# A change to a kernel

A Trainium2 kernel in Tile for eight cores. Each change is traced through the code before it is run; then its result is given, and at the end why.

## The inputs

From the reference program:

~~~python
D_MODEL = 2048
BATCH = 1
SEQ = 512
DEPTH = 1
GRID_W = 64
R_HEADS = 16
R_HEAD_DIM = 64
R_WIDTH = R_HEADS * R_HEAD_DIM
DECAY_LORA = 64
ICLR_LORA = 64
A_Q_HEADS = 16
A_KV_HEADS = 4
A_HEAD_DIM = 64
A_GROUP = A_Q_HEADS // A_KV_HEADS
A_WIDTH = A_Q_HEADS * A_HEAD_DIM
A_KV_WIDTH = A_KV_HEADS * A_HEAD_DIM
AXIS_DIM = A_HEAD_DIM // 2
Q_BLOCK = 128
ROPE_THETA = 10000.0
N_BRANCHES = 2
NORM_EPS = 1e-6
GN_EPS = 64e-5
SHIFT_SIZES = (R_WIDTH, R_WIDTH, R_WIDTH, 2 * DECAY_LORA, 2 * ICLR_LORA)
SHIFT_WIDTH = 3 * R_WIDTH + 2 * DECAY_LORA + 2 * ICLR_LORA
REST_SIZES = (R_WIDTH, A_WIDTH, A_KV_WIDTH, A_KV_WIDTH, A_WIDTH, N_BRANCHES * D_MODEL)
D_IN = SHIFT_WIDTH + 2 * R_WIDTH // 2 * 1 + 2 * A_WIDTH + 2 * A_KV_WIDTH + N_BRANCHES * D_MODEL - R_WIDTH + R_WIDTH // 1 * 0
kernel_name = "hybrid_rwkv7_axial_gqa_gated_block"
_first_inputs = setup_float32
_narrow_inputs = setup_float32
~~~

The reference program's inputs, by name, type and shape, before any split over the cores:

~~~text
x: bfloat16 [1, 512, 2048]
norm_g: bfloat16 [1, 2048]
w_in: bfloat16 [1, 2048, 11008]
shift_mu: bfloat16 [1, 2, 3328]
w0: bfloat16 [1, 2, 1024]
w_up: bfloat16 [1, 2, 64, 1024]
a0: bfloat16 [1, 2, 1024]
a_up: bfloat16 [1, 2, 64, 1024]
k_k: bfloat16 [1, 1024]
k_a: bfloat16 [1, 1024]
r_k: bfloat16 [1, 1024]
gn_w: bfloat16 [1, 1024]
gn_b: bfloat16 [1, 1024]
q_norm_g: bfloat16 [1, 64]
k_norm_g: bfloat16 [1, 64]
w_branch_rwkv: bfloat16 [1, 1024, 2048]
w_branch_attn: bfloat16 [1, 1024, 2048]
w_out: bfloat16 [1, 2048, 2048]
final_norm_g: bfloat16 [2048]
~~~

## The kernel

This version passes the check below. Parts that the changes do not touch are left out, as marked.

~~~python
from contextlib import ExitStack
import numpy as np
import ml_dtypes
import concourse.bass as bass
import concourse.tile as tile
from concourse import mybir
from concourse.masks import make_identity
BF = mybir.dt.bfloat16
F32 = mybir.dt.float32
ACT = mybir.ActivationFunctionType
ALU = mybir.AluOpType
AX = mybir.AxisListType
ALL = ("core_a", "core_b", "hbm")
GROUPS = [list(range(8))]
T, D, KT = 512, 2048, 16
NC4 = 12
KDEC = float(np.exp(-0.5))
def input_shard_spec():
    return {
        "w0": (None, None, ALL),
        "w_up": (None, None, None, ALL),
        "a0": (None, None, ALL),
        "a_up": (None, None, None, ALL),
        "k_k": (None, ALL),
        "k_a": (None, ALL),
        "r_k": (None, ALL),
        "gn_w": (None, ALL),
        "gn_b": (None, ALL),
        "w_branch_rwkv": (None, None, ALL),
        "w_branch_attn": (None, None, ALL),
        "w_out": (None, None, ALL),
        "final_norm_g": (ALL,),
    }
def _constants():
    p = np.arange(128)
    ident = np.eye(128)
    blockones = (p[:, None] // 64 == p[None, :] // 64).astype(np.float64)
    center = ident - blockones / 64.0
    perm = np.zeros((128, 128))
    for i in range(64):
        perm[2 * i + 1, 2 * i] = -1.0
        perm[2 * i, 2 * i + 1] = 1.0
    low = (p[:, None] < 64).astype(np.float64)
    dup = low * (p[:, None] == p[None, :] % 64)
    dperm = np.concatenate([perm[:, 0:64], perm[:, 0:64]], axis=1) * low
    ones64 = low * np.ones((128, 128))
    q = p % 64
    f = np.arange(64)
    masks = []
    for d in range(2):
        before = (q[:, None] < f[None, :]) if d == 0 else (q[:, None] > f[None, :])
        upto = before | (q[:, None] == f[None, :])
        after = (q[:, None] > f[None, :]) if d == 0 else (q[:, None] < f[None, :])
        masks += [-1.0 * before, 1.0 * upto, -1.0 * after]
    eye = (q[:, None] == f[None, :]).astype(np.float64)
    cb = np.concatenate([ident, blockones, center, perm, dup, dperm, ones64] + masks + [eye], axis=1)
    t = np.arange(T)
    freqs = 10000.0 ** (-np.arange(0, 32, 2, dtype=np.float64) / 32.0)
    ang = np.concatenate([(t // 64)[:, None] * freqs, (t % 64)[:, None] * freqs], axis=1)
    pair = q // 2
    cs = np.concatenate([np.cos(ang)[:, pair].T, np.sin(ang)[:, pair].T], axis=1)
    return cb.astype(ml_dtypes.bfloat16), cs.astype(np.float32)
def kernel(tc, ins, outs):
    nc = tc.nc
    V, A, G, PE, SP = nc.vector, nc.scalar, nc.gpsimd, nc.tensor, nc.sync
    x, w_in, out = ins["x"], ins["w_in"], outs[0]
    pid = nc.partition_id()
    cb_np, cs_np = _constants()
    cb_d = nc.inline_tensor(cb_np, name="cbt")
    cs_d = nc.inline_tensor(cs_np, name="cst")
    stack = ExitStack()
    with stack:
        sb = stack.enter_context(tc.sbuf_pool(name="sb", bufs=1))
        mmp = stack.enter_context(tc.psum_pool(name="mm", bufs=2))
        axp = stack.enter_context(tc.psum_pool(name="aux", bufs=4))
        atp = stack.enter_context(tc.psum_pool(name="atp", bufs=2))
        def S(shape, name, dt=BF, tag=None, bufs=None):
            if tag is None:
                return sb.tile(shape, dt, name=name)
            return sb.tile(shape, dt, name=name, tag=tag, bufs=bufs)
        def aux(shape, dt=F32):
            return axp.tile(shape, dt, name="aux", tag="aux")
        def mmt():
            return mmp.tile([128, T], F32, name="mm", tag="mm")
        def att(shape, dt=F32):
            return atp.tile(shape, dt, name="att", tag="att")
        xt = [S([128, D], f"x{i}", tag="c4", bufs=NC4) for i in range(4)]
        prow_g = S([16, 128], "prow_g")
        prow = S([21, 128], "prow")
        mu = ins["shift_mu"]
        ident0 = S([128, 128], "ident0")
        make_identity(nc, ident0[:])
        ET = mybir.EngineType
        phase1 = ExitStack()
        phase1.enter_context(tc.manual_schedule(engines={ET.SP, ET.PE, ET.Activation, ET.DVE}))
        A.preload_act_table_set("natural_log_exp_and_others")
        def after(bi, other):
            tc.add_manual_dep(bi.ins, other.ins.name, mybir.DependencyInfo(
                mybir.DependencyClass.Sync, mybir.DependencyReason.DATA), reason="dma order")
        def ldx(i):
            SP.dma_start(out=xt[i][:], in_=x[0, i * 128:(i + 1) * 128, :])
        def ldmu(i):
            m3 = mu[0, i, 0:3072].rearrange("(j r c) -> j r c", j=3, r=8)
            SP.dma_start(out=prow[3 * i:3 * i + 3, :], in_=m3[:, bass.ds(pid, 1), :].rearrange("j r c -> j (r c)"))
            SP.dma_start(out=prow[6 + 2 * i:8 + 2 * i, :], in_=mu[0, i, 3072:3328].rearrange("(j c) -> j c", j=2))
        ldx(0)
        SP.dma_start(out=prow_g[:], in_=ins["norm_g"][0, :].rearrange("(a p) -> a p", p=128))
        ldx(1)
        ldmu(0)
        ldx(2)
        ldmu(1)
        ldx(3)
        SP.dma_start(out=prow[10:12, :], in_=ins["w0"][0])
        SP.dma_start(out=prow[12:14, :], in_=ins["a0"][0])
        for i, nm in enumerate(["k_k", "k_a", "r_k", "gn_w", "gn_b"]):
            SP.dma_start(out=prow[14 + i:15 + i, :], in_=ins[nm][0:1, :])
        for j, nm in enumerate(["q_norm_g", "k_norm_g"]):
            SP.dma_start(out=prow[19 + j:20 + j, :].rearrange("o (e c) -> o e c", e=2),
                         in_=ins[nm][0:1, :].unsqueeze(1).to_broadcast([1, 2, 64]))
        junk = S([128, 1024], "junk", tag="f2", bufs=9)
        junk2 = S([128, 1024], "junk2", tag="f2", bufs=9)
        gate = [None]
        def loadw(name, parts, eng=SP):
            n = sum(c for _, c in parts)
            t = S([128, KT, n], name, tag="c4", bufs=NC4)
            o = 0
            for col, c in parts:
                bi = eng.dma_start(out=t[:, :, o:o + c],
                                   in_=w_in[0, :, bass.ds(col, c)].rearrange("(k p) c -> p k c", p=128))
                if gate[0] is not None:
                    after(bi, gate[0])
                o += c
            return t
        def load2(name, rows, nk=KT):
            ts = []
            for i in range(nk // 8):
                t = S([128, 8, 256], f"{name}{i}", tag="c4", bufs=NC4)
                bi = SP.dma_start(out=t[:], in_=rows[i * 1024:(i + 1) * 1024].rearrange("(k p) c -> p k c", p=128))
                if gate[0] is not None:
                    after(bi, gate[0])
                ts.append(t)
            return ts
        w_lora = load2("w_lora", w_in[0, :, 3072:3328])
        w_k = loadw("w_k", [(pid * 128 + 1024, 128)])
        upw = S([128, 2, 128], "upw")
        SP.dma_start(out=upw[:, 0, :], in_=ins["w_up"][0].rearrange("d r c -> (d r) c"))
        SP.dma_start(out=upw[:, 1, :], in_=ins["a_up"][0].rearrange("d r c -> (d r) c"))
        w_r = loadw("w_r", [(pid * 128, 128)])
        cb = S([128, cb_np.shape[1]], "cb")
        SP.dma_start(out=cb[:], in_=cb_d[:, :])
        ident, blockones, center, perm = (cb[:, i * 128:(i + 1) * 128] for i in range(4))
        dup, dperm, ones64 = (cb[0:64, i * 128:(i + 1) * 128] for i in range(4, 7))
        m0 = 7 * 128
        maskT = [cb[:, m0 + 192 * d: m0 + 192 * d + 128] for d in range(2)]
        maskN = [cb[:, m0 + 192 * d + 128: m0 + 192 * d + 192] for d in range(2)]
        eye = cb[:, m0 + 384: m0 + 448]
        w_v = loadw("w_v", [(pid * 128 + 2048, 128)])
        epsx = S([128, 1], "epsx", F32)
        V.memset(epsx[:], 1e-6)
        epsgn = S([128, 1], "epsgn", F32)
        V.memset(epsgn[:], 64e-5)
        ln220 = S([128, 1], "ln220", F32)
        V.memset(ln220[:], float(10.0 * np.log(2.0)))
        gT = S([128, 16], "gT", F32)
        pg = aux([128, 16], BF)
        PE.transpose(pg[:], prow_g[:], ident0[0:16, 0:16])
        V.tensor_copy(gT[:], pg[:])
        PADC = 2
        hT = S([128, KT, T + 2 * PADC], "hT", tag="hT", bufs=1)
        G.memset(hT[:, :, 0:PADC], 0.0)
        G.memset(hT[:, :, T + PADC:], 0.0)
        ssx = S([128, 4, 2], "ssx", F32)
        rsx = S([128, 4], "rsx", F32)
        dg = S([128, 4, 128], "dg")
        def stats(i):
            A.activation(junk[:], xt[i][:, 0:1024], ACT.Square, accum_out=ssx[:, i, 0:1])
            V.scalar_tensor_tensor(junk2[:], xt[i][:, 1024:2048], 1.0, xt[i][:, 1024:2048], ALU.mult, ALU.mult, accum_out=ssx[:, i, 1:2])
            V.tensor_tensor(rsx[:, i:i + 1], ssx[:, i, 0:1], ssx[:, i, 1:2], ALU.add)
            A.activation(rsx[:, i:i + 1], rsx[:, i:i + 1], ACT.Ln, scale=1.0 / D, bias=epsx[:])
            A.activation(rsx[:, i:i + 1], rsx[:, i:i + 1], ACT.Exp, scale=-0.5)
            V.tensor_scalar(dg[:, i, :], ident0[:], rsx[:, i:i + 1], None, ALU.mult)
        stats(0)
        for i in range(4):
            lo = PADC + i * 128
            pts = []
            for g in range(4):
                if i % 2 == 0:
                    pt = aux([128, 4, 128])
                else:
                    pt = (mmt() if g < 2 else att([128, T]))[:].rearrange("p (k t) -> p k t", k=4)
                pts.append(pt)
                for k4 in range(4):
                    k = g * 4 + k4
                    PE.matmul(pt[:, k4, :], xt[i][:, k * 128:(k + 1) * 128], dg[:, i, :], start=True, stop=True)
            if i < 3:
                stats(i + 1)
            for g in range(4):
                nv = (4, 4, 2, 0)[g]
                if nv:
                    V.tensor_tensor(hT[:, g * 4:g * 4 + nv, lo:lo + 128], pts[g][:, 0:nv, :],
                                    gT[:, g * 4:g * 4 + nv].unsqueeze(2).to_broadcast([128, nv, 128]), ALU.mult)
                for k4 in range(nv, 4):
                    k = g * 4 + k4
                    A.activation(hT[:, k, lo:lo + 128], pts[g][:, k4, :], ACT.Copy, scale=gT[:, k:k + 1])
        def proj(ps, w, lo, n, c0_=0, cn=128):
            for k in range(KT):
                PE.matmul(ps, w[:, k, c0_:c0_ + cn] if not isinstance(w, list) else w[k // 8][:, k % 8, c0_:c0_ + cn], hT[:, k, PADC + lo:PADC + lo + n], start=(k == 0), stop=(k == KT - 1))
        par = S([128, 21], "par", F32)
        pp = att([128, 22], BF)
        PE.transpose(pp[:, 0:21], prow[:], ident0[0:21, 0:21])
        V.tensor_copy(par[:], pp[:, 0:21])
        def pc(i):
            return par[:, i:i + 1]
        c0 = S([128, 5], "c0", F32)
        V.tensor_tensor(c0[:, 0:3], par[:, 0:3], par[:, 3:6], ALU.add)
        V.tensor_tensor(c0[:, 3:5], par[:, 6:8], par[:, 8:10], ALU.add)
        V.tensor_scalar(c0[:], c0[:], -1.0, 1.0, ALU.mult, ALU.add)
        half = S([128, 6], "half", F32)
        V.tensor_scalar(half[:, 0:4], par[:, 10:14], 0.5, None, ALU.mult)
        V.tensor_scalar(half[:, 4:5], pc(15), 0.5, None, ALU.mult)
        V.tensor_scalar(half[:, 5:6], pc(15), -0.5, 1.0, ALU.mult, ALU.add)
        qg8 = S([128, 1], "qg8", F32)
        V.tensor_scalar(qg8[:], pc(19), 0.125, None, ALU.mult)
        ps_l = aux([128, 2, 66])
        for j in range(2):
            for k in range(KT):
                PE.matmul(ps_l[:, j, :], w_lora[k // 8][:, k % 8, 128 * j:128 * j + 128], hT[:, k, bass.ds(pid * 64 + (PADC - 1), 66)],
                          start=(k == 0), stop=(k == KT - 1))
        lsh = S([128, 2, 64], "lsh", F32)
        lown = S([128, 2, 64], "lown")
        for j in range(2):
            A.activation(lsh[:, j, :], ps_l[:, j, 1:65], ACT.Copy, scale=c0[:, 3 + j:4 + j])
            V.scalar_tensor_tensor(lsh[:, j, :], ps_l[:, j, 0:64], pc(6 + j), lsh[:, j, :], ALU.mult, ALU.add)
            dst = lsh if j == 0 else lown
            V.scalar_tensor_tensor(dst[:, j, :], ps_l[:, j, 2:66], pc(8 + j), lsh[:, j, :], ALU.mult, ALU.add)
        A.activation(lown[:, 0, :], lsh[:, 0, :], ACT.Tanh)
        lall = S([128, 8, 128], "lall")
        oa_all = S([128, 8, T], "oa_all")
        PAT = "R p f -> S p R f"
        with tc.collective(replica_groups=GROUPS, shared_outs=[lall[:], oa_all[:]], sems=2) as cc1:
            cc1.remote_dma_broadcast_einops(lall[:], lown[:].rearrange("p j t -> p (j t)"), remote_sem=cc1.sems[0], repeat=PAT)
            cc1.wait_inc(cc1.sems[0], 16, acquire=[lall[:]])
        smask = [S([128, T], f"smask{d}") for d in range(2)]
        for d in range(2):
            G.memset(smask[d][:], 1.0)
            edge = 0 if d == 0 else 63
            G.memset(smask[d][:].rearrange("p (n t) -> p n t", t=64)[:, :, edge:edge + 1], 0.0)
        sh = [S([128, T], f"sh{j}", F32, tag="f2", bufs=9) for j in range(3)]
        shb = [S([128, T], f"shb{j}") for j in range(3)]
        rb, kb, vb = shb
        v3 = lambda t: t[:].rearrange("p (n t) -> p n t", t=64)
        def shift(j, ps):
            A.activation(sh[j][:], ps[:], ACT.Copy, scale=c0[:, j:j + 1])
            V.scalar_tensor_tensor(sh[j][:, 1:T], ps[:, 0:T - 1], pc(j), sh[j][:, 1:T], ALU.mult, ALU.add)
            V.scalar_tensor_tensor(shb[j][:, 0:T - 1], ps[:, 1:T], pc(3 + j), sh[j][:, 0:T - 1], ALU.mult, ALU.add)
            V.tensor_copy(shb[j][:, T - 1:T], sh[j][:, T - 1:T])
        lws, thas, cums, E1, e2s, ar, bt, kt_, keff = [], [], [], [], [], [], [], [], []
        ps_k = mmt()
        proj(ps_k[:], w_k, 0, T)
        ps_r = mmt()
        proj(ps_r[:, 0:256], w_r, 0, 256)
        pws, pas = [], []
        for d in range(2):
            rows = slice(64 * d, 64 * d + 64)
            pw = aux([128, T])
            gate[0] = PE.matmul(pw[:].rearrange("p (r t) -> p r t", r=8), upw[rows, 0, :], lall[rows, :, 0:64], start=True, stop=True)
            pws.append(pw)
        for d in range(2):
            rows = slice(64 * d, 64 * d + 64)
            pa = aux([128, T])
            PE.matmul(pa[:].rearrange("p (r t) -> p r t", r=8), upw[rows, 1, :], lall[rows, :, 64:128], start=True, stop=True)
            pas.append(pa)
        w_q = loadw("w_q", [(pid * 128 + 4352, 128)])
        kvh = pid // 2
        w_kv = loadw("w_kv", [(kvh * 64 + 5376, 64), (kvh * 64 + 5632, 64)])
        cs = S([128, 2 * T], "cs", F32, tag="PTc", bufs=1)
        after(SP.dma_start(out=cs[:], in_=cs_d[:, :]), gate[0])
        cosT, sinT = cs[:, 0:T], cs[:, T:2 * T]
        shift(1, ps_k)
        for d in range(2):
            lw = S([128, T], f"lw{d}", F32, tag="f2", bufs=9)
            A.activation(lw[:], pws[d][:], ACT.Tanh, scale=0.5, bias=half[:, d:d + 1])
            lws.append(lw)
        ksqr = S([128, T], "ksqr", tag="b1", bufs=8)
        A.activation(ksqr[:], kb[:], ACT.Square, scale=pc(14))
        for d in range(2):
            tha = S([128, T], f"tha{d}", tag="b1", bufs=8)
            A.activation(tha[:], pas[d][:], ACT.Tanh, scale=0.5, bias=half[:, 2 + d:3 + d])
            thas.append(tha)
        inv = [S([128, T], f"inv{i}", F32, tag="f2", bufs=9) for i in range(3)]
        pkk = aux([128, T])
        PE.matmul(pkk[:], blockones, ksqr[:], start=True, stop=True)
        proj(ps_r[:, 256:512], w_r, 256, 256)
        for d in range(2):
            V.tensor_scalar(lws[d][:], lws[d][:], -0.5 * KDEC, -0.5 * KDEC, ALU.mult, ALU.add)
            cum = S([128, T], f"cum{d}", F32, tag="f2", bufs=9)
            if d == 0:
                V.tensor_tensor_scan(cum[:], smask[0][:], lws[d][:], 0.0, ALU.mult, ALU.add)
                V.tensor_scalar(inv[0][:], pkk[:], 1e-24, None, ALU.max)
            else:
                V.tensor_tensor_scan(cum[:, ::-1], smask[1][:, ::-1], lws[d][:, ::-1], 0.0, ALU.mult, ALU.add)
            cums.append(cum)
            e1 = S([128, 8, 65], f"e1{d}")
            G.memset(e1[:, :, 64 * d:64 * d + 1], 1.0)
            E1.append(e1)
            e2s.append(S([128, T], f"e2{d}", tag="b1", bufs=8))
        A.preload_act_table_set("natural_log_exp_and_others")
        A.activation(inv[0][:], inv[0][:], ACT.Ln, scale=float(2.0 ** 20))
        A.activation(inv[0][:], inv[0][:], ACT.Exp, scale=-0.5, bias=ln220[:])
        kkn = S([128, T], "kkn")
        V.scalar_tensor_tensor(kkn[:], kb[:], pc(14), inv[0][:], ALU.mult, ALU.mult)
        for d in range(2):
            o = 1 - d
            A.activation(E1[d][:, :, o:o + 64], v3(cums[d]), ACT.Exp)
            A.activation(e2s[d][:], cums[d][:], ACT.Exp, scale=-1.0)
        ps_v = mmt()
        proj(ps_v[:], w_v, 0, T)
        for d in range(2):
            o = 1 - d
            tha, e1, e2 = thas[d], E1[d], e2s[d]
            inc, exc = e1[:, :, o:o + 64], e1[:, :, 1 - o:65 - o]
            ar_d = S([128, 2, 8, 64], f"ar{d}")
            sg = S([128, T], f"sg{d}", tag="b1", bufs=8)
            V.tensor_scalar(sg[:], tha[:], 0.5, 0.5, ALU.mult, ALU.add)
            bt_d = S([128, T], f"bt{d}")
            V.tensor_tensor(sg[:], sg[:], kkn[:], ALU.mult)
# ... lines 327 to 344 left out
        (wb_r,) = load2("wb_r", ins["w_branch_rwkv"][0], 8)
        w_o = load2("w_o", ins["w_out"][0])
        xo = S([128, 4, 256], "xo")
        after(SP.dma_start(out=xo[:], in_=x[0, :, bass.ds(pid * 256, 256)].rearrange("(i p) c -> p i c", p=128)), gate[0])
        gf = S([128, 256], "gf")
        after(SP.dma_start(out=gf[:], in_=ins["final_norm_g"][:].unsqueeze(0).to_broadcast([128, 256])), gate[0])
# ... lines 351 to 361 left out
        RH = [S([128, 2, 4, 2, 64], f"RH{d}") for d in range(2)]
        btt = [S([128, 4, 128], f"btt{d}") for d in range(2)]
        ktt = [S([128, 4, 128], f"ktt{d}") for d in range(2)]
        def tr4(srcs):
            p_ = aux([128, 4, 128], BF)
            for b in range(4):
                PE.transpose(p_[:, b, :], srcs(b), ident)
            return p_
# ... lines 370 to 377 left out
        AM, KM, NM, XT = [], [], [], []
# ... lines 379 to 461 left out
        for d in range(2):
            WU = WUs[d]
# ... lines 464 to 476 left out
        for d in range(2):
            WU = WUs[d]
# ... lines 479 to 495 left out
        for i in range(1, 7):
            for d in range(2):
                n, nx = orders[d][i], orders[d][i + 1]
                dcol = 64 if d == 0 else 0
                pS = aux([128, 64])
                for h in range(2):
                    PE.matmul(pS[hs(h), :], PTm[d][hs(h), n, :], Sst[d][hs(h), n, :], start=True, stop=True)
                V.scalar_tensor_tensor(Sst[d][:, nx, :], pS[:], E1[d][:, n, dcol:dcol + 1], Qh[d][:, n, :], ALU.mult, ALU.add)
        ps_q = mmt()
        proj(ps_q[:], w_q, 0, T)
        qg = S([128, T], "qg", tag="b1", bufs=8)
        qsq = S([128, T], "qsq", tag="b1", bufs=8)
        A.activation(qsq[:], ps_q[:], ACT.Square)
        A.activation(qg[:], ps_q[:], ACT.Copy, scale=qg8[:])
        ps_kv = mmt()
        proj(ps_kv[:], w_kv, 0, T)
        kg = S([64, T], "kg", tag="b1", bufs=8)
        ksq = S([64, T], "ksq", tag="b1", bufs=8)
        va = S([128, T], "va")
        A.activation(ksq[:], ps_kv[0:64, :], ACT.Square)
        A.activation(kg[:], ps_kv[0:64, :], ACT.Copy, scale=par[0:64, 20:21])
        V.tensor_copy(va[64:128, :], ps_kv[64:128, :])
        for i, (lhs, sq) in ((1, (blockones, qsq)), (2, (ones64, ksq))):
            p_ = att([128, T])
            PE.matmul(p_[:], lhs, sq[:], start=True, stop=True)
            if i == 1:
                A.preload_act_table_set("natural_log_exp_and_others")
# ... lines 523 to 525 left out
        for i, (lhs1, lhs2, src, nm) in enumerate(((None, perm, qg, "q"), (dup, dperm, kg, "k"))):
# ... lines 527 to 547 left out
        PT = S([128, 2, 4, T], "PT", tag="PTc", bufs=1)
        for qt in range(4):
            for e in range(2):
# ... lines 551 to 553 left out
                nm = sb.tile([128, 1], F32, name=f"nm{qt}{e}")
                V.tensor_reduce(nm[:], psc[:], AX.X, ALU.max, negate=True)
                pe_ = S([128, T], f"pe{qt}{e}", tag="pe", bufs=3)
                sm = sb.tile([128, 1], F32, name=f"sm{qt}{e}")
                A.activation(pe_[:], psc[:], ACT.Exp, bias=nm[:], accum_out=sm[:])
                V.reciprocal(sm[:], sm[:])
                V.tensor_scalar(pe_[:], pe_[:], sm[:], None, ALU.mult)
                p_ = att([128, 4, 128], BF)
                for c in range(4):
                    PE.transpose(p_[:, c, :], pe_[:, c * 128:(c + 1) * 128], ident)
                A.copy(PT[:, e, :, qt * 128:(qt + 1) * 128], p_[:])
        zs = S([128, 6, T], "zs")
        for i, (w, c) in enumerate(((w_za, 0), (w_zr, 0), (w_ga, 0), (w_ga, 128), (w_gr, 0), (w_gr, 128))):
            ps = mmt()
            proj(ps[:], w, 0, T, c0_=c)
            if i % 2 == 0:
                A.activation(zs[:, i, :], ps[:], ACT.Copy, scale=0.5)
            else:
                V.tensor_scalar(zs[:, i, :], ps[:], 0.5, None, ALU.mult)
        tz = S([128, 2, T], "tz")
        A.activation(tz[:], zs[:, 0:2, :], ACT.Tanh)
        A.activation(zs[:, 2:6, :], zs[:, 2:6, :], ACT.Tanh)
        for i in range(2):
            V.scalar_tensor_tensor(zs[:, i, :], tz[:, i, :], 1.0, zs[:, i, :], ALU.add, ALU.mult)
        V.tensor_scalar(zs[:, 2:6, :], zs[:, 2:6, :], 0.5, 0.5, ALU.mult, ALU.add)
        sza, szr = zs[:, 0, :], zs[:, 1, :]
        sga, sgr = zs[:, 2:4], zs[:, 4:6]
        po = att([128, T])
        for c in range(4):
            for e in range(2):
                PE.matmul(po[hs(e), :], vat[:, c, :], PT[:, e, c, :], start=(c == 0), stop=(c == 3))
        oa = S([128, T], "oa")
        V.tensor_tensor(oa[:], po[:], sza, ALU.mult)
        cc1.remote_dma_broadcast_einops(oa_all[:], oa[:], remote_sem=cc1.sems[1], repeat=PAT)
        cc1.wait_inc(cc1.sems[1], 16, acquire=[oa_all[:]])
        ma = S([128, 2, T], "ma")
        for m in range(2):
            pm = mmt()
            for k in range(8):
                PE.matmul(pm[:], wb_a[:, k, m * 128:(m + 1) * 128], oa_all[:, k, :], start=(k == 0), stop=(k == 7))
            V.tensor_tensor(ma[:, m, :], pm[:], sga[:, m, :], ALU.mult)
        pO = aux([128, 8, 64])
        for n in range(8):
            for h in range(2):
                ds_ = [d for d in range(2) if not (d == 0 and n == 0) and not (d == 1 and n == 7)]
                for i, d in enumerate(ds_):
                    PE.matmul(pO[hs(h), n, :], Sst[d][hs(h), n, :], Rp[d][hs(h), n, :], start=(i == 0), stop=(i == len(ds_) - 1))
# ... lines 601 to 609 left out
        A.preload_act_table_set("natural_log_exp_and_others")
        A.activation(grs[:], pvr[:], ACT.Ln, scale=1.0 / 64, bias=epsgn[:])
        A.activation(grs[:], grs[:], ACT.Exp, scale=-0.5)
        gnv = S([128, T], "gnv", F32, tag="f2", bufs=9)
        V.tensor_tensor(gnv[:], pcn[:], grs[:], ALU.mult)
        V.scalar_tensor_tensor(gnv[:], gnv[:], pc(17), cvb[:], ALU.mult, ALU.add)
        orr = S([128, T], "orr")
        V.tensor_tensor(orr[:], gnv[:], szr, ALU.mult)
        W2 = 258
        or_all = S([128, 8, T], "or_all", tag="hT", bufs=1)
        mg_all = [S([128, 8, 256], f"mgall{i}", tag="c4", bufs=NC4) for i in range(4)]
        yall = [S([128, 8, W2], f"yall{i}", tag="c4", bufs=NC4) for i in range(4)]
        cc2_cm = tc.collective(replica_groups=GROUPS, shared_outs=[t[:] for t in [or_all] + mg_all + yall], sems=9)
        cc2 = stack.enter_context(cc2_cm)
        def gather2(i, dst, src):
            cc2.remote_dma_broadcast_einops(dst, src, remote_sem=cc2.sems[i], repeat=PAT)
            cc2.wait_inc(cc2.sems[i], 16, acquire=[dst])
        gather2(0, or_all[:], orr[:])
        for i in range(4):
            tok = slice(i * 128, (i + 1) * 128)
            pm = mmt()
            for m in range(2):
                for k in range(8):
                    PE.matmul(pm[:, m * 128:(m + 1) * 128], wb_r[:, k, m * 128:(m + 1) * 128], or_all[:, k, tok], start=(k == 0), stop=(k == 7))
            mr = S([128, 2, 128], f"mr{i}", F32, tag="f2", bufs=9)
            mg = S([128, 2, 128], f"mg{i}")
            V.tensor_tensor(mr[:], pm[:, 0:256].rearrange("p (m t) -> p m t", m=2), sgr[:, :, tok], ALU.mult)
            V.tensor_tensor(mg[:], mr[:], ma[:, :, tok], ALU.add)
            gather2(1 + i, mg_all[i][:], mg[:].rearrange("p m t -> p (m t)"))
        for i in range(4):
            tok = slice(i * 128, (i + 1) * 128)
            py = aux([128, 256])
            for k in range(KT):
                PE.matmul(py[:], mg_all[i][:, k // 2, (k % 2) * 128:(k % 2) * 128 + 128], w_o[k // 8][:, k % 8, :], start=(k == 0), stop=(k == KT - 1))
            y = S([128, 256], f"y{i}", F32, tag="f2", bufs=9)
            ys = S([128, 256], f"ys{i}", F32, tag="f2", bufs=9)
            msg = S([128, W2], f"msg{i}")
            V.tensor_tensor(y[:], py[:], xo[:, i, :], ALU.add)
            sy = S([128, 1], f"sy{i}", F32)
            A.activation(ys[:], y[:], ACT.Square, accum_out=sy[:])
            V.tensor_copy(msg[:, 256:257], sy[:])
            V.tensor_tensor(msg[:, 257:258], sy[:], msg[:, 256:257], ALU.subtract)
            V.tensor_tensor(msg[:, 0:256], y[:], gf[:], ALU.mult)
            gather2(5 + i, yall[i][:], msg[:])
        A.preload_act_table_set("natural_log_exp_and_others")
        for i in range(4):
            tok = slice(i * 128, (i + 1) * 128)
            st = S([128, 1], f"st{i}", F32)
            V.tensor_reduce(st[:], yall[i][:, :, 256:258], AX.XY, ALU.add)
            A.activation(st[:], st[:], ACT.Ln, scale=1.0 / D, bias=epsx[:])
            A.activation(st[:], st[:], ACT.Exp, scale=-0.5)
            fo = S([128, 8, 256], f"fo{i}", tag="c4", bufs=NC4)
            V.tensor_scalar(fo[:], yall[i][:, :, 0:256], st[:], None, ALU.mult)
            SP.dma_start(out=out[0, tok, :].rearrange("p (r c) -> p r c", r=8), in_=fo[:])
~~~

## The check

Each version is built for the chip and then run in the instruction-level simulator with its race detector on. The run must end, and the outputs must be finite and agree with the reference within bounds. A version can fail by a data race, a semaphore race, a deadlock, NaN or inf, wrong values, a read of memory that it has not written, or a refusal by the build. The simulator fills memory that was never written with NaN and refuses most reads of bytes that still belong to an earlier tile. Tile gives a tile its slot at its first write; tiles of one tag take their slots in the order in which the code first writes them, while other ready work may be reordered; a deadlock over slots is found when the kernel is built.

## Change 1, to the kernel above

~~~diff
--- before.py
+++ after.py
@@ -13,7 +13,7 @@
 ALL = ("core_a", "core_b", "hbm")
 GROUPS = [list(range(8))]
 T, D, KT = 512, 2048, 16
-NC4 = 12
+NC4 = 11
 KDEC = float(np.exp(-0.5))
 def input_shard_spec():
     return {
@@ -59,15 +59,18 @@
     ang = np.concatenate([(t // 64)[:, None] * freqs, (t % 64)[:, None] * freqs], axis=1)
     pair = q // 2
     cs = np.concatenate([np.cos(ang)[:, pair].T, np.sin(ang)[:, pair].T], axis=1)
-    return cb.astype(ml_dtypes.bfloat16), cs.astype(np.float32)
+    fl = np.ones((8, 66))
+    fl[0, 64] = fl[7, 65] = 0.0
+    return cb.astype(ml_dtypes.bfloat16), cs.astype(np.float32), fl.astype(np.float32)
 def kernel(tc, ins, outs):
     nc = tc.nc
     V, A, G, PE, SP = nc.vector, nc.scalar, nc.gpsimd, nc.tensor, nc.sync
     x, w_in, out = ins["x"], ins["w_in"], outs[0]
     pid = nc.partition_id()
-    cb_np, cs_np = _constants()
+    cb_np, cs_np, fl_np = _constants()
     cb_d = nc.inline_tensor(cb_np, name="cbt")
     cs_d = nc.inline_tensor(cs_np, name="cst")
+    fl_d = nc.inline_tensor(fl_np, name="flt")
     stack = ExitStack()
     with stack:
         sb = stack.enter_context(tc.sbuf_pool(name="sb", bufs=1))
@@ -84,7 +87,8 @@
             return mmp.tile([128, T], F32, name="mm", tag="mm")
         def att(shape, dt=F32):
             return atp.tile(shape, dt, name="att", tag="att")
-        xt = [S([128, D], f"x{i}", tag="c4", bufs=NC4) for i in range(4)]
+        xw = S([66, D], "xw", tag="c4", bufs=NC4)
+        flag = S([66, 1], "flag", F32)
         prow_g = S([16, 128], "prow_g")
         prow = S([21, 128], "prow")
         mu = ins["shift_mu"]
@@ -93,30 +97,26 @@
         ET = mybir.EngineType
         phase1 = ExitStack()
         phase1.enter_context(tc.manual_schedule(engines={ET.SP, ET.PE, ET.Activation, ET.DVE}))
+        def after(bi, other):
+            tc.add_manual_dep(bi.ins, getattr(other, "ins", other).name, mybir.DependencyInfo(
+                mybir.DependencyClass.Sync, mybir.DependencyReason.DATA), reason="dma order")
+        SP.dma_start(out=xw[0:64, :], in_=x[0, bass.ds(pid * 64, 64), :])
+        SP.dma_start(out=xw[64:65, :], in_=x[0, bass.ds((pid * 64 + (T - 1)) % T, 1), :])
+        SP.dma_start(out=xw[65:66, :], in_=x[0, bass.ds((pid * 64 + 64) % T, 1), :])
+        A.dma_start(out=flag[:], in_=fl_d[bass.ds(pid, 1), :].rearrange("o p -> p o"))
+        A.dma_start(out=prow_g[:], in_=ins["norm_g"][0, :].rearrange("(a p) -> a p", p=128))
+        A.dma_start(out=prow[10:12, :], in_=ins["w0"][0])
+        A.dma_start(out=prow[12:14, :], in_=ins["a0"][0])
         A.preload_act_table_set("natural_log_exp_and_others")
-        def after(bi, other):
-            tc.add_manual_dep(bi.ins, other.ins.name, mybir.DependencyInfo(
-                mybir.DependencyClass.Sync, mybir.DependencyReason.DATA), reason="dma order")
-        def ldx(i):
-            SP.dma_start(out=xt[i][:], in_=x[0, i * 128:(i + 1) * 128, :])
-        def ldmu(i):
+        for i in range(2):
             m3 = mu[0, i, 0:3072].rearrange("(j r c) -> j r c", j=3, r=8)
-            SP.dma_start(out=prow[3 * i:3 * i + 3, :], in_=m3[:, bass.ds(pid, 1), :].rearrange("j r c -> j (r c)"))
-            SP.dma_start(out=prow[6 + 2 * i:8 + 2 * i, :], in_=mu[0, i, 3072:3328].rearrange("(j c) -> j c", j=2))
-        ldx(0)
-        SP.dma_start(out=prow_g[:], in_=ins["norm_g"][0, :].rearrange("(a p) -> a p", p=128))
-        ldx(1)
-        ldmu(0)
-        ldx(2)
-        ldmu(1)
-        ldx(3)
-        SP.dma_start(out=prow[10:12, :], in_=ins["w0"][0])
-        SP.dma_start(out=prow[12:14, :], in_=ins["a0"][0])
+            G.dma_start(out=prow[3 * i:3 * i + 3, :], in_=m3[:, bass.ds(pid, 1), :].rearrange("j r c -> j (r c)"))
+            G.dma_start(out=prow[6 + 2 * i:8 + 2 * i, :], in_=mu[0, i, 3072:3328].rearrange("(j c) -> j c", j=2))
         for i, nm in enumerate(["k_k", "k_a", "r_k", "gn_w", "gn_b"]):
-            SP.dma_start(out=prow[14 + i:15 + i, :], in_=ins[nm][0:1, :])
+            G.dma_start(out=prow[14 + i:15 + i, :], in_=ins[nm][0:1, :])
         for j, nm in enumerate(["q_norm_g", "k_norm_g"]):
-            SP.dma_start(out=prow[19 + j:20 + j, :].rearrange("o (e c) -> o e c", e=2),
-                         in_=ins[nm][0:1, :].unsqueeze(1).to_broadcast([1, 2, 64]))
+            G.dma_start(out=prow[19 + j:20 + j, :].rearrange("o (e c) -> o e c", e=2),
+                        in_=ins[nm][0:1, :].unsqueeze(1).to_broadcast([1, 2, 64]))
         junk = S([128, 1024], "junk", tag="f2", bufs=9)
         junk2 = S([128, 1024], "junk2", tag="f2", bufs=9)
         gate = [None]
@@ -145,16 +145,6 @@
         upw = S([128, 2, 128], "upw")
         SP.dma_start(out=upw[:, 0, :], in_=ins["w_up"][0].rearrange("d r c -> (d r) c"))
         SP.dma_start(out=upw[:, 1, :], in_=ins["a_up"][0].rearrange("d r c -> (d r) c"))
-        w_r = loadw("w_r", [(pid * 128, 128)])
-        cb = S([128, cb_np.shape[1]], "cb")
-        SP.dma_start(out=cb[:], in_=cb_d[:, :])
-        ident, blockones, center, perm = (cb[:, i * 128:(i + 1) * 128] for i in range(4))
-        dup, dperm, ones64 = (cb[0:64, i * 128:(i + 1) * 128] for i in range(4, 7))
-        m0 = 7 * 128
-        maskT = [cb[:, m0 + 192 * d: m0 + 192 * d + 128] for d in range(2)]
-        maskN = [cb[:, m0 + 192 * d + 128: m0 + 192 * d + 192] for d in range(2)]
-        eye = cb[:, m0 + 384: m0 + 448]
-        w_v = loadw("w_v", [(pid * 128 + 2048, 128)])
         epsx = S([128, 1], "epsx", F32)
         V.memset(epsx[:], 1e-6)
         epsgn = S([128, 1], "epsgn", F32)
@@ -165,46 +155,46 @@
         pg = aux([128, 16], BF)
         PE.transpose(pg[:], prow_g[:], ident0[0:16, 0:16])
         V.tensor_copy(gT[:], pg[:])
-        PADC = 2
-        hT = S([128, KT, T + 2 * PADC], "hT", tag="hT", bufs=1)
-        G.memset(hT[:, :, 0:PADC], 0.0)
-        G.memset(hT[:, :, T + PADC:], 0.0)
-        ssx = S([128, 4, 2], "ssx", F32)
-        rsx = S([128, 4], "rsx", F32)
-        dg = S([128, 4, 128], "dg")
-        def stats(i):
-            A.activation(junk[:], xt[i][:, 0:1024], ACT.Square, accum_out=ssx[:, i, 0:1])
-            V.scalar_tensor_tensor(junk2[:], xt[i][:, 1024:2048], 1.0, xt[i][:, 1024:2048], ALU.mult, ALU.mult, accum_out=ssx[:, i, 1:2])
-            V.tensor_tensor(rsx[:, i:i + 1], ssx[:, i, 0:1], ssx[:, i, 1:2], ALU.add)
-            A.activation(rsx[:, i:i + 1], rsx[:, i:i + 1], ACT.Ln, scale=1.0 / D, bias=epsx[:])
-            A.activation(rsx[:, i:i + 1], rsx[:, i:i + 1], ACT.Exp, scale=-0.5)
-            V.tensor_scalar(dg[:, i, :], ident0[:], rsx[:, i:i + 1], None, ALU.mult)
-        stats(0)
-        for i in range(4):
-            lo = PADC + i * 128
-            pts = []
-            for g in range(4):
-                if i % 2 == 0:
-                    pt = aux([128, 4, 128])
-                else:
-                    pt = (mmt() if g < 2 else att([128, T]))[:].rearrange("p (k t) -> p k t", k=4)
-                pts.append(pt)
+        ssx = S([66, 2], "ssx", F32)
+        rsx = S([66, 1], "rsx", F32)
+        dg = S([66, 66], "dg")
+        A.activation(junk[0:66, :], xw[:, 0:1024], ACT.Square, accum_out=ssx[:, 0:1])
+        V.scalar_tensor_tensor(junk2[0:66, :], xw[:, 1024:2048], 1.0, xw[:, 1024:2048], ALU.mult, ALU.mult, accum_out=ssx[:, 1:2])
+        V.tensor_tensor(rsx[:], ssx[:, 0:1], ssx[:, 1:2], ALU.add)
+        A.activation(rsx[:], rsx[:], ACT.Ln, scale=1.0 / D, bias=epsx[0:66, :])
+        A.activation(rsx[:], rsx[:], ACT.Exp, scale=-0.5)
+        V.tensor_scalar(dg[:], ident0[0:66, 0:66], rsx[:], flag[:], ALU.mult, ALU.mult)
+        hown = S([128, KT, 64], "hown")
+        hedge = S([128, KT, 2], "hedge")
+        for g in range(4):
+            pt = aux([128, 4, 66])
+            for k4 in range(4):
+                k = g * 4 + k4
+                PE.matmul(pt[:, k4, :], xw[:, k * 128:(k + 1) * 128], dg[:], start=True, stop=True)
+            gs = slice(g * 4, g * 4 + 4)
+            if g < 3:
+                V.tensor_tensor(hown[:, gs, :], pt[:, :, 0:64], gT[:, gs].unsqueeze(2).to_broadcast([128, 4, 64]), ALU.mult)
+            else:
                 for k4 in range(4):
-                    k = g * 4 + k4
-                    PE.matmul(pt[:, k4, :], xt[i][:, k * 128:(k + 1) * 128], dg[:, i, :], start=True, stop=True)
-            if i < 3:
-                stats(i + 1)
-            for g in range(4):
-                nv = (4, 4, 2, 0)[g]
-                if nv:
-                    V.tensor_tensor(hT[:, g * 4:g * 4 + nv, lo:lo + 128], pts[g][:, 0:nv, :],
-                                    gT[:, g * 4:g * 4 + nv].unsqueeze(2).to_broadcast([128, nv, 128]), ALU.mult)
-                for k4 in range(nv, 4):
-                    k = g * 4 + k4
-                    A.activation(hT[:, k, lo:lo + 128], pts[g][:, k4, :], ACT.Copy, scale=gT[:, k:k + 1])
-        def proj(ps, w, lo, n, c0_=0, cn=128):
+                    A.activation(hown[:, g * 4 + k4, :], pt[:, k4, 0:64], ACT.Copy, scale=gT[:, g * 4 + k4:g * 4 + k4 + 1])
+            V.tensor_tensor(hedge[:, gs, :], pt[:, :, 64:66], gT[:, gs].unsqueeze(2).to_broadcast([128, 4, 2]), ALU.mult)
+        NQ = 4
+        hq = [S([128, 8, KT // NQ, 64], f"hq{i}") for i in range(NQ)]
+        lall = S([128, 8, 128], "lall")
+        oa_all = S([128, 8, T], "oa_all")
+        PAT = "R p f -> S p R f"
+        cc1 = phase1.enter_context(tc.collective(replica_groups=GROUPS, shared_outs=[t[:] for t in hq + [lall, oa_all]], sems=NQ + 2))
+        for q in range(NQ):
+            kq = KT // NQ
+            cc1.remote_dma_broadcast_einops(hq[q][:].rearrange("p r k t -> p r (k t)"),
+                                            hown[:, q * kq:(q + 1) * kq, :].rearrange("p k t -> p (k t)"),
+                                            remote_sem=cc1.sems[q], repeat=PAT)
+            cc1.wait_inc(cc1.sems[q], 16, acquire=[hq[q][:]])
+        def proj(ps, w, r0=0, nr=8, c0_=0, cn=128):
             for k in range(KT):
-                PE.matmul(ps, w[:, k, c0_:c0_ + cn] if not isinstance(w, list) else w[k // 8][:, k % 8, c0_:c0_ + cn], hT[:, k, PADC + lo:PADC + lo + n], start=(k == 0), stop=(k == KT - 1))
+                wk = w[k // 8][:, k % 8, c0_:c0_ + cn] if isinstance(w, list) else w[:, k, c0_:c0_ + cn]
+                PE.matmul(ps.rearrange("p (r t) -> p r t", t=64), wk, hq[k // kq][:, r0:r0 + nr, k % kq, :],
+                          start=(k == 0), stop=(k == KT - 1))
         par = S([128, 21], "par", F32)
         pp = att([128, 22], BF)
         PE.transpose(pp[:, 0:21], prow[:], ident0[0:21, 0:21])
@@ -224,8 +214,11 @@
         ps_l = aux([128, 2, 66])
         for j in range(2):
             for k in range(KT):
-                PE.matmul(ps_l[:, j, :], w_lora[k // 8][:, k % 8, 128 * j:128 * j + 128], hT[:, k, bass.ds(pid * 64 + (PADC - 1), 66)],
-                          start=(k == 0), stop=(k == KT - 1))
+                wk = w_lora[k // 8][:, k % 8, 128 * j:128 * j + 128]
+                PE.matmul(ps_l[:, j, 1:65], wk, hown[:, k, :], start=(k == 0), stop=(k == KT - 1))
+            for k in range(KT):
+                wk = w_lora[k // 8][:, k % 8, 128 * j:128 * j + 128]
+                PE.matmul(ps_l[:, j, 0:66:65], wk, hedge[:, k, :], start=(k == 0), stop=(k == KT - 1))
         lsh = S([128, 2, 64], "lsh", F32)
         lown = S([128, 2, 64], "lown")
         for j in range(2):
@@ -234,12 +227,19 @@
             dst = lsh if j == 0 else lown
             V.scalar_tensor_tensor(dst[:, j, :], ps_l[:, j, 2:66], pc(8 + j), lsh[:, j, :], ALU.mult, ALU.add)
         A.activation(lown[:, 0, :], lsh[:, 0, :], ACT.Tanh)
-        lall = S([128, 8, 128], "lall")
-        oa_all = S([128, 8, T], "oa_all")
-        PAT = "R p f -> S p R f"
-        with tc.collective(replica_groups=GROUPS, shared_outs=[lall[:], oa_all[:]], sems=2) as cc1:
-            cc1.remote_dma_broadcast_einops(lall[:], lown[:].rearrange("p j t -> p (j t)"), remote_sem=cc1.sems[0], repeat=PAT)
-            cc1.wait_inc(cc1.sems[0], 16, acquire=[lall[:]])
+        cc1.remote_dma_broadcast_einops(lall[:], lown[:].rearrange("p j t -> p (j t)"), remote_sem=cc1.sems[NQ], repeat=PAT)
+        cc1.wait_inc(cc1.sems[NQ], 16, acquire=[lall[:]])
+        gate[0] = cc1.last_trigger
+        w_r = loadw("w_r", [(pid * 128, 128)])
+        cb = S([128, cb_np.shape[1]], "cb")
+        SP.dma_start(out=cb[:], in_=cb_d[:, :])
+        ident, blockones, center, perm = (cb[:, i * 128:(i + 1) * 128] for i in range(4))
+        dup, dperm, ones64 = (cb[0:64, i * 128:(i + 1) * 128] for i in range(4, 7))
+        m0 = 7 * 128
+        maskT = [cb[:, m0 + 192 * d: m0 + 192 * d + 128] for d in range(2)]
+        maskN = [cb[:, m0 + 192 * d + 128: m0 + 192 * d + 192] for d in range(2)]
+        eye = cb[:, m0 + 384: m0 + 448]
+        w_v = loadw("w_v", [(pid * 128 + 2048, 128)])
         smask = [S([128, T], f"smask{d}") for d in range(2)]
         for d in range(2):
             G.memset(smask[d][:], 1.0)
@@ -256,14 +256,14 @@
             V.tensor_copy(shb[j][:, T - 1:T], sh[j][:, T - 1:T])
         lws, thas, cums, E1, e2s, ar, bt, kt_, keff = [], [], [], [], [], [], [], [], []
         ps_k = mmt()
-        proj(ps_k[:], w_k, 0, T)
+        proj(ps_k[:], w_k)
         ps_r = mmt()
-        proj(ps_r[:, 0:256], w_r, 0, 256)
+        proj(ps_r[:, 0:256], w_r, 0, 4)
         pws, pas = [], []
         for d in range(2):
             rows = slice(64 * d, 64 * d + 64)
             pw = aux([128, T])
-            gate[0] = PE.matmul(pw[:].rearrange("p (r t) -> p r t", r=8), upw[rows, 0, :], lall[rows, :, 0:64], start=True, stop=True)
+            PE.matmul(pw[:].rearrange("p (r t) -> p r t", r=8), upw[rows, 0, :], lall[rows, :, 0:64], start=True, stop=True)
             pws.append(pw)
         for d in range(2):
             rows = slice(64 * d, 64 * d + 64)
@@ -290,7 +290,7 @@
         inv = [S([128, T], f"inv{i}", F32, tag="f2", bufs=9) for i in range(3)]
         pkk = aux([128, T])
         PE.matmul(pkk[:], blockones, ksqr[:], start=True, stop=True)
-        proj(ps_r[:, 256:512], w_r, 256, 256)
+        proj(ps_r[:, 256:512], w_r, 4, 4)
         for d in range(2):
             V.tensor_scalar(lws[d][:], lws[d][:], -0.5 * KDEC, -0.5 * KDEC, ALU.mult, ALU.add)
             cum = S([128, T], f"cum{d}", F32, tag="f2", bufs=9)
@@ -314,7 +314,7 @@
             A.activation(E1[d][:, :, o:o + 64], v3(cums[d]), ACT.Exp)
             A.activation(e2s[d][:], cums[d][:], ACT.Exp, scale=-1.0)
         ps_v = mmt()
-        proj(ps_v[:], w_v, 0, T)
+        proj(ps_v[:], w_v)
         for d in range(2):
             o = 1 - d
             tha, e1, e2 = thas[d], E1[d], e2s[d]
@@ -502,13 +502,13 @@
                     PE.matmul(pS[hs(h), :], PTm[d][hs(h), n, :], Sst[d][hs(h), n, :], start=True, stop=True)
                 V.scalar_tensor_tensor(Sst[d][:, nx, :], pS[:], E1[d][:, n, dcol:dcol + 1], Qh[d][:, n, :], ALU.mult, ALU.add)
         ps_q = mmt()
-        proj(ps_q[:], w_q, 0, T)
+        proj(ps_q[:], w_q)
         qg = S([128, T], "qg", tag="b1", bufs=8)
         qsq = S([128, T], "qsq", tag="b1", bufs=8)
         A.activation(qsq[:], ps_q[:], ACT.Square)
         A.activation(qg[:], ps_q[:], ACT.Copy, scale=qg8[:])
         ps_kv = mmt()
-        proj(ps_kv[:], w_kv, 0, T)
+        proj(ps_kv[:], w_kv)
         kg = S([64, T], "kg", tag="b1", bufs=8)
         ksq = S([64, T], "ksq", tag="b1", bufs=8)
         va = S([128, T], "va")
@@ -565,7 +565,7 @@
         zs = S([128, 6, T], "zs")
         for i, (w, c) in enumerate(((w_za, 0), (w_zr, 0), (w_ga, 0), (w_ga, 128), (w_gr, 0), (w_gr, 128))):
             ps = mmt()
-            proj(ps[:], w, 0, T, c0_=c)
+            proj(ps[:], w, c0_=c)
             if i % 2 == 0:
                 A.activation(zs[:, i, :], ps[:], ACT.Copy, scale=0.5)
             else:
@@ -584,8 +584,8 @@
                 PE.matmul(po[hs(e), :], vat[:, c, :], PT[:, e, c, :], start=(c == 0), stop=(c == 3))
         oa = S([128, T], "oa")
         V.tensor_tensor(oa[:], po[:], sza, ALU.mult)
-        cc1.remote_dma_broadcast_einops(oa_all[:], oa[:], remote_sem=cc1.sems[1], repeat=PAT)
-        cc1.wait_inc(cc1.sems[1], 16, acquire=[oa_all[:]])
+        cc1.remote_dma_broadcast_einops(oa_all[:], oa[:], remote_sem=cc1.sems[NQ + 1], repeat=PAT)
+        cc1.wait_inc(cc1.sems[NQ + 1], 16, acquire=[oa_all[:]])
         ma = S([128, 2, T], "ma")
         for m in range(2):
             pm = mmt()
@@ -616,26 +616,27 @@
         orr = S([128, T], "orr")
         V.tensor_tensor(orr[:], gnv[:], szr, ALU.mult)
         W2 = 258
-        or_all = S([128, 8, T], "or_all", tag="hT", bufs=1)
+        or_all = [S([128, 8, 256], f"or_all{i}", tag="c4", bufs=NC4) for i in range(2)]
         mg_all = [S([128, 8, 256], f"mgall{i}", tag="c4", bufs=NC4) for i in range(4)]
         yall = [S([128, 8, W2], f"yall{i}", tag="c4", bufs=NC4) for i in range(4)]
-        cc2_cm = tc.collective(replica_groups=GROUPS, shared_outs=[t[:] for t in [or_all] + mg_all + yall], sems=9)
+        cc2_cm = tc.collective(replica_groups=GROUPS, shared_outs=[t[:] for t in or_all + mg_all + yall], sems=10)
         cc2 = stack.enter_context(cc2_cm)
         def gather2(i, dst, src):
             cc2.remote_dma_broadcast_einops(dst, src, remote_sem=cc2.sems[i], repeat=PAT)
             cc2.wait_inc(cc2.sems[i], 16, acquire=[dst])
-        gather2(0, or_all[:], orr[:])
+        for i in range(2):
+            gather2(i, or_all[i][:], orr[:, i * 256:(i + 1) * 256])
         for i in range(4):
             tok = slice(i * 128, (i + 1) * 128)
             pm = mmt()
             for m in range(2):
                 for k in range(8):
-                    PE.matmul(pm[:, m * 128:(m + 1) * 128], wb_r[:, k, m * 128:(m + 1) * 128], or_all[:, k, tok], start=(k == 0), stop=(k == 7))
+                    PE.matmul(pm[:, m * 128:(m + 1) * 128], wb_r[:, k, m * 128:(m + 1) * 128], or_all[i // 2][:, k, (i % 2) * 128:(i % 2) * 128 + 128], start=(k == 0), stop=(k == 7))
             mr = S([128, 2, 128], f"mr{i}", F32, tag="f2", bufs=9)
             mg = S([128, 2, 128], f"mg{i}")
             V.tensor_tensor(mr[:], pm[:, 0:256].rearrange("p (m t) -> p m t", m=2), sgr[:, :, tok], ALU.mult)
             V.tensor_tensor(mg[:], mr[:], ma[:, :, tok], ALU.add)
-            gather2(1 + i, mg_all[i][:], mg[:].rearrange("p m t -> p (m t)"))
+            gather2(2 + i, mg_all[i][:], mg[:].rearrange("p m t -> p (m t)"))
         for i in range(4):
             tok = slice(i * 128, (i + 1) * 128)
             py = aux([128, 256])
@@ -650,7 +651,7 @@
             V.tensor_copy(msg[:, 256:257], sy[:])
             V.tensor_tensor(msg[:, 257:258], sy[:], msg[:, 256:257], ALU.subtract)
             V.tensor_tensor(msg[:, 0:256], y[:], gf[:], ALU.mult)
-            gather2(5 + i, yall[i][:], msg[:])
+            gather2(6 + i, yall[i][:], msg[:])
         A.preload_act_table_set("natural_log_exp_and_others")
         for i in range(4):
             tok = slice(i * 128, (i + 1) * 128)
~~~

### Trace

1. Hunks in order.
 - `NC4` goes from 12 to 11: depth of SBUF tag `c4`.
 - `_constants` returns a third array `fl` (8 x 66), which becomes `fl_d`.
 - `xt` (four `c4` tiles) becomes one `xw` of [66, 2048]; `flag` [66, 1] is new.
 - Loads: `xw` on SP, `flag`, `prow_g`, `w0`, `a0` on A, the other `prow` rows on G. `after` uses `getattr`.
 - `w_r`, `cb`, `w_v` move behind the lora gather.
 - `hT` goes; `hown`, `hedge`, `hq[0..3]` come, with 66-row statistics.
 - `cc1` opens earlier on `phase1`, with 6 semaphores and 6 shared outputs.
 - `proj` reads `hq`; `ps_l` gets separate own and edge groups.
 - `gate[0]` becomes `cc1.last_trigger`.
 - `or_all` leaves tag `hT` for two `c4` tiles; `cc2` has 10 semaphores and 10 shared outputs.

2. Edge rows. Core 0 loads token (0+511)%512 = 511 into row 64, and core 7 loads (448+64)%512 = 0 into row 65. `fl[0, 64] = fl[7, 65] = 0.0` is multiplied into the diagonal by `V.tensor_scalar(dg[:], ident0[0:66, 0:66], rsx[:], flag[:], ...)`. Core 3 loads 192..255, 191 and 256 with flags of 1. All 66 rows of `xw` and `flag` are written before use, and the two pointer scalars are both F32. The edges come out as the zero pads did.

3. Statistics. `junk[0:66, :]` and `junk2[0:66, :]` are write-only scratch. `epsx[0:66, :]` is memset earlier in V's order. The matmul has K = 66 with output columns of 66, and `pt` takes 4*66*4 = 1056 bytes, within a 2 KiB bank. Tag `aux` sees `pg`, then pt0..pt2 fill four slots; pt3 takes `pg`'s slot after the `gT` copy, and `ps_l` takes a released `pt`. No cycle there.

4. Is every byte of `hown` and `hedge` written? For g = 0, 1, 2 the vector line covers k 0..11; for g = 3 the four activations cover 12..15; `hedge[:, gs, :]` covers all four groups. At g = 3 both A and V read one bank, an access the Trainium skill's PSUM page calls a collision if simultaneous. Tile orders same-bank pairs of engines within a tensor, so this closes.

5. `ps_l`. For j = 0, 16 matmuls accumulate into columns 1..64, then 16 into `0:66:65`, which is columns 0 and 65. Does the second `start=True` ruin the first group? By the Trainium skill's page on PSUM it clears bits over the bank, not data, and the first group has already ended. The j = 1 group likewise opens after j = 0 is complete. Afterwards columns 0..65 hold previous token, 64 own tokens, next token, as the readers `0:64`, `1:65`, `2:66` expect.

6. `hq` and `proj`. With NQ = 4, `kq` = 4. Piece q sends `hown[:, 4q:4q+4, :]`, 256 elements, to a destination view [128, 8, 256]. In `proj`, k = 0 reads `hq[0][:, r0:r0+nr, 0, :]`, k = 7 reads `hq[1][..., 3, :]`, k = 15 reads `hq[3][..., 3, :]`. `ps_r[:, 0:256]` uses r0 = 0, nr = 4 and the second half r0 = 4, nr = 4: 256 columns each. Semaphores 0..3 serve `hq`, 4 serves `lall`, 5 serves `oa_all`; each has one broadcast and one wait of 16, so no count mixes.

7. Moved loads. `cb`'s first readers, such as `blockones` in `pkk`, stand after the move; earlier transposes use `ident0`. `w_r` is read by `proj(ps_r[:, 0:256], w_r, 0, 4)` later on. The gate waits for the `lall` trigger, whose source `lown` needs only `w_lora`, `hown`, `hedge` and parameters, all loaded ungated. No loop through SP arises there.

8. Tag `c4` during loading. Printed early tiles are xw, w_lora0, w_lora1, w_k, w_r, w_v, w_q, w_kv. The loads for w_za, w_zr, w_ga, w_gr and wb_a are in lines left out, then come wb_r, w_o0, w_o1. A late weight may have to wait for an earlier one such as `w_q` to be released by its projection. SP still has `xo` and `gf` behind it, both used only at the end, so such a wait resolves once PE proceeds.

9. Tag `c4` at `cc2`. Could the shared outputs be short of slots? Before, `cc2` named `or_all` under tag `hT` plus 4 `mg_all` and 4 `yall` in `c4`: 8 tiles. Alongside them `wb_r`, `w_o0`, `w_o1` were live, making 8 + 3 = 11 of 12.
 After, `shared_outs=[t[:] for t in or_all + mg_all + yall]` names 2 + 4 + 4 = 10 in `c4`. The three weights are still live: `wb_r` is read by the matmul after `gather2(i, or_all[i][:], ...)`, and `w_o` by the one after `gather2(2 + i, ...)`. That is 13 against 11 slots.

10. Does the collective need all ten at once? Its peers write these tiles remotely, so a core can announce readiness only when the memory is its own; the list is handed over when the collective is entered. If readiness covers the list, ten slots must be held before the first gather. The weights hold three, leaving eight, so the last two `yall` wait for `wb_r` and `w_o`. `wb_r` is released only after matmuls reading `or_all`, whose gather waits for that readiness. The cycle closes.
 If instead each tile takes its slot at its own gather, the count is lower: or0, or1, mg0..3, wb_r, w_o0, w_o1 are 9, yall0 and yall1 make 11, and yall2 reuses a released `or_all` or `wb_r` slot. The printed lines do not show which form holds. The single list at entry favours the first.

11. `cc1` under the same test: `hq`, `lall`, `oa_all` are untagged, with slots of their own, so its entry waits for no release. Its exit moves to the end of `phase1`, which is not printed; the `oa_all` gather previously came after the exit too.

12. SBUF growth. `hT` took 16*516*2 = 16512 bytes; `hq` takes 4*4096 = 16384, `hown` 2048, `hedge` 64. `dg` drops from 1024 to 132 bytes, and `c4` loses one slot of 8*258*2 = 4128. The total shrinks.

13. Weighing. The arithmetic of edges, gather and projections holds, and no race or unwritten read was found. The one standing fault is step 9: thirteen `c4` tiles are needed around the entry of `cc2` against eleven slots. A slot cycle reported at build is the likeliest first failure; a pass depends on shared outputs being claimed one gather at a time.

Verdict before the run: it deadlocks (chance of passing: 36 in 100).

### Result

The version deadlocked.

~~~text
concourse.bass_interp.DeadlockException: Deadlock detected!
Tile yall1_1994 (needed by I-1997, InstRemoteDMABroadcastHostgenTriggerAnt from kernel.py::623) is waiting for a slot of tag 'c4' of pool 'sb' (bufs=11); only 10 of that tag's slots are held (by mgall0_1989, mgall1_1990, mgall2_1991, mgall3_1992, or_all0_1987, or_all1_1988, w_o0_505, w_o1_507, wb_r0_503, yall0_1993).
Tile yall2_1995 (needed by I-1997, InstRemoteDMABroadcastHostgenTriggerAnt from kernel.py::623) is waiting for a slot of tag 'c4' of pool 'sb' (bufs=11); only 10 of that tag's slots are held (by mgall0_1989, mgall1_1990, mgall2_1991, mgall3_1992, or_all0_1987, or_all1_1988, w_o0_505, w_o1_507, wb_r0_503, yall0_1993).
If the tiles on a line above must be live at the same time, raise bufs= for their tag or give some of them another tag.
Core 0, ins I-1999, InstRemoteDMABroadcastHostgenTriggerAnt from kernel.py::625 deadlocked waiting for instruction I-1997, InstRemoteDMABroadcastHostgenTriggerAnt from kernel.py::623 to complete in instruction I-1999
Core 0, ins I-2000, InstRemoteWaitInc from kernel.py::626 deadlocked waiting for instruction I-1999, InstRemoteDMABroadcastHostgenTriggerAnt from kernel.py::625 to complete in instruction I-2000
Core 0, ins I-2000, InstRemoteWaitInc from kernel.py::626 deadlocked waiting for instruction I-1997, InstRemoteDMABroadcastHostgenTriggerAnt from kernel.py::623 to start in instruction I-2000
Core 0, ins I-2001, InstRemoteDMABroadcastHostgenTriggerAnt from kernel.py::625 deadlocked waiting for instruction I-1997, InstRemoteDMABroadcastHostgenTriggerAnt from kernel.py::623 to complete in instruction I-2001
Core 0, ins I-2001, InstRemoteDMABroadcastHostgenTriggerAnt from kernel.py::625 deadlocked waiting for instruction I-2000, InstRemoteWaitInc from kernel.py::626 to start in instruction I-2001
[cut]
~~~

## Trying a fix

Steps 9 and 10 found it. Line 623, the entry of `cc2`, is I-1997 and wants all ten shared outputs at once; with `wb_r`, `w_o0` and `w_o1` that is 13 `c4` tiles against bufs=11. `yall1` and `yall2` wait; four dead `hq` slots can carry the surplus.

~~~diff
--- before.py
+++ after.py
@@ -180,5 +180,5 @@
             V.tensor_tensor(hedge[:, gs, :], pt[:, :, 64:66], gT[:, gs].unsqueeze(2).to_broadcast([128, 4, 2]), ALU.mult)
         NQ = 4
-        hq = [S([128, 8, KT // NQ, 64], f"hq{i}") for i in range(NQ)]
+        hq = [S([128, 8, KT // NQ, 64], f"hq{i}", tag="hq", bufs=NQ) for i in range(NQ)]
         lall = S([128, 8, 128], "lall")
         oa_all = S([128, 8, T], "oa_all")
@@ -617,6 +617,6 @@
         V.tensor_tensor(orr[:], gnv[:], szr, ALU.mult)
         W2 = 258
-        or_all = [S([128, 8, 256], f"or_all{i}", tag="c4", bufs=NC4) for i in range(2)]
-        mg_all = [S([128, 8, 256], f"mgall{i}", tag="c4", bufs=NC4) for i in range(4)]
+        or_all = [S([128, 8, 256], f"or_all{i}", tag="hq", bufs=NQ) for i in range(2)]
+        mg_all = [S([128, 8, 256], f"mgall{i}", tag="hq" if i < 2 else "c4", bufs=NQ if i < 2 else NC4) for i in range(4)]
         yall = [S([128, 8, W2], f"yall{i}", tag="c4", bufs=NC4) for i in range(4)]
         cc2_cm = tc.collective(replica_groups=GROUPS, shared_outs=[t[:] for t in or_all + mg_all + yall], sems=10)
~~~

At the entry of `cc2` tag `c4` then holds two `mg_all`, four `yall` and three weights, 9 of 11. `or_all` and two `mg_all` take the four `hq` slots, whose last printed readers are the `zs` projections, before `cc2`. All these tiles are 4096 bytes per partition, so no space is added. The risk is the left-out end of `phase1`, should it hold `hq` longer, or another fault that the deadlock hid. Chance of passing: 77 in 100.

The patched version passed the check.

The run confirms that the slot shortage at the entry of `cc2` was the fault and that no second one lay behind it for the check; the patched version was not run on a chip. The patch cures the fault. It moves four tiles where two would balance 13 against 11, and no run tested either hunk alone. It gives up separate memory for `hq`: the entry now also waits for the last `hq` reads.

## Why change 1 failed

The deciding rule comes from the message: the trigger at the entry of the collective needs the slots of listed outputs before any gather runs. `wb_r` and `w_o` give up theirs only after matmuls on gathered tiles, so they cannot free one for that entry. Before the change `or_all` had tag `hT`, and `c4` needed 8 + 3 = 11 of 12 slots. The printed lines do not say what became of `yall3` or of the eleventh slot.

On a chip. The build stops while the instructions are being ordered, so no program exists and nothing reaches a chip.

The trace in hindsight. The verdict before the run was right, and step 9 decided it with a count that recounts correctly. Step 10 gave the cycle but left open whether slots are claimed at entry or per gather; the message settles this for entry. Step 10 is inexact in "so the last two `yall` wait": the tiles named as waiting are `yall1` and `yall2`. Step 8 rested on left-out lines for the late weights. Step 12 is right in direction. The doubt in step 11 about the exit of `cc1` is not shown by the message, and the patched version passed with that exit where the change put it.

To carry over. When a tile listed in a collective's shared outputs moves into a shared tag, or that tag loses slots, count all listed tiles of the tag together with every tile of the tag that is first written before the collective and whose last reader depends on that collective's gathers.
